# A change to a kernel

A Trainium2 kernel in Tile. Each change is traced through the code before it is run; then its result is given, and at the end why.

## The inputs

From the reference program:

~~~python
D_MODEL = 1024
BATCH = 1
SEQ = 256
DEPTH = 2
CHUNK = 64
Q_BLOCK = 128
HEAD_DIM = 64
FOX_HEADS = 8
FOX_DIM = FOX_HEADS * HEAD_DIM
GLA_HEADS = 4
GLA_DK = 64
GLA_DV = 128
GLA_QK = GLA_HEADS * GLA_DK
GLA_V = GLA_HEADS * GLA_DV
GLA_RANK = 16
GLA_TAU = 16.0
MIX_WIDTH = FOX_DIM + GLA_V
IN_COLS = 3 * FOX_DIM + FOX_HEADS + 2 * GLA_QK + 2 * GLA_V + GLA_RANK
S5_GROUP = 16
S5_GROUPS = D_MODEL // S5_GROUP
S5_STATE = 64
D_FF = 2816
N_EXPERTS = 8
TOP_K = 2
EXPERT_FF = 2816
N_EVEN = (DEPTH + 1) // 2
N_ODD = DEPTH // 2
EPS = 1e-6
DEPTH_2 = 1
CTX_LEN = 256
GRID_W = 64
N_MOD = 6
DA_HEADS = 8
DA_QK = 64
DA_V = 2 * DA_QK
DA_QK_COLS = DA_HEADS * 2 * DA_QK
DA_WIDTH = DA_HEADS * DA_V
ROPE_THETA = 10000.0
ROPE_FREQS = DA_QK // 4
RW_HEADS = 16
RW_HEAD = 64
RW_WIDTH = RW_HEADS * RW_HEAD
RW_W_LORA = 64
RW_A_LORA = 64
RW_G_LORA = 128
RW_SHIFT_CH = 3 * RW_WIDTH + RW_W_LORA + RW_A_LORA + RW_G_LORA
RW_LN_EPS = 64e-5
L2_EPS = 1e-12
N_BRANCH = 2
PEER_HEADS = 8
def setup_inputs(seed=0):
    out = dict(first_inputs(seed))
    for name, value in second_inputs(seed + 1).items():
        if name != "x":
            out[name + "_2"] = value
    return out
def setup_inputs(seed=0):
    import zlib
    import numpy as np
    out = dict(_drawn_inputs(seed))
    spreads = {}
    factors = {'e_gla_b2': 7.483,
     'e_gla_norm': 3.203,
     'o_norm_mix': 4.398,
     'o_mod_mix_b': 3.004,
     'o_lam_re': 64.0,
     'o_b_re': 2.898,
     'o_c_im': 2.9,
     'b_mod_2': 2.897,
     'norm1_g_2': 4.469,
     'q_norm_g_2': 8.0,
     'k_norm_g_2': 8.0,
     'diff_out_g_2': 39.144,
     'rw_w_up_2': 22.558,
     'rw_a_up_2': 4.417,
     'rw_ln_g_2': 55.464,
     'rw_ln_b_2': 64.0,
     'norm2_g_2': 23.744,
     'diff_lambda_2': 2.7,
     'rw_k_a_2': 2.767}
    for name, (base, spread) in spreads.items():
        noise = np.random.default_rng([zlib.crc32(name.encode()), seed]).standard_normal(out[name].shape)
        drawn = base * np.exp(spread * noise) if base else spread * noise
        out[name] = jnp.asarray(drawn.astype(out[name].dtype))
    for name, factor in factors.items():
        out[name] = (out[name] * factor).astype(out[name].dtype)
    return out
~~~

## The kernel

This version passes the check below. Parts that the changes do not touch are left out, as marked.

~~~python
import math
from contextlib import ExitStack
import numpy as np
import concourse.bass as bass
import concourse.tile as tile
from concourse import mybir
F32, F32R = mybir.dt.float32, mybir.dt.float32r
U32 = mybir.dt.uint32
I32 = mybir.dt.int32
AF = mybir.ActivationFunctionType
OP = mybir.AluOpType
AX = mybir.AxisListType
PSUM, DRAM = bass.MemoryType.PSUM, bass.MemoryType.DRAM
T = 256
D = 1024
KT = 8
EPS = 1e-6
NEG = -1.0e30
FT = 22
UNITS = (6, 4, 3, 3, 3, 2, 2, 2)
NSLOT = 32 * sum(UNITS)
PARTS = []
for _r in range(8):
    _s, _u = 32 * sum(UNITS[:_r]), UNITS[_r]
    for _n in (4, 2, 1):
        while _u >= _n:
# ... lines 27 to 32 stand in the diff
    v = np.asarray(v, np.float32).reshape(-1)
    return np.ascontiguousarray(v.reshape(-1, 128).T)
def xlay(x):
    return np.ascontiguousarray(x.T.reshape(-1, 128, x.shape[0]).transpose(1, 0, 2))
def wlay(w, g=256):
    k, n = w.shape
    return np.ascontiguousarray(w.reshape(k // 128, 128, n // g, g).transpose(2, 1, 0, 3))
def host(inp):
    g = {k: np.asarray(v) for k, v in inp.items()}
    A = {}
    pv = {}
    A["x"] = xlay(g["x"][0])
    eye = np.eye(128, dtype=np.float32)
    A["ident"] = eye
    s = np.arange(128)
    A["cmask"] = np.where(s[None, :] <= s[:, None], 0.0, NEG).astype(np.float32)
    oh = np.zeros((128, 8 * 128), np.float32)
    for h in range(8):
        oh[32 + h, h * 128:(h + 1) * 128] = 1.0
    A["onehot8"] = oh[32:40]
    lm = np.zeros((128, 8, 128), np.uint32)
    for i, L in enumerate((64, 32, 16, 8, 4, 2, 1)):
        blk = s // (2 * L)
        up = (s // L) % 2
        lm[:, i, :] = (blk[:, None] == blk[None, :]) & (up[:, None] == 0) & (up[None, :] == 1)
    lm[:, 7, :] = np.eye(128)
    A["lmask"] = lm
    mw = np.concatenate([wlay(g[n][0]) for n in ("e_mod_mix_w", "e_mod_ffn_w", "o_mod_mix_w", "o_mod_ffn_w", "w_mod_2")])
    A["mods"] = mw.reshape(18, 4, 128, 4, 2, 256).transpose(0, 3, 2, 1, 4, 5)
    pv["modb"] = np.concatenate([cols(g[n]) for n in ("e_mod_mix_b", "e_mod_ffn_b", "o_mod_mix_b", "o_mod_ffn_b", "b_mod_2")], 1)
    pv["c"] = cols(g["c"])
    pv["c2"] = cols(g["c_2"])
    pv["cctx"] = cols(g["c_ctx_2"])
    for n in ("e_norm_mix", "e_norm_ffn", "o_norm_mix", "o_norm_ffn", "final_norm", "norm1_g_2", "norm2_g_2"):
        pv[n] = cols(g[n])
    w = g["e_w_in"][0]
    fq, fk, fv, ff, gq, gk, gv, gg, glr = np.split(w, np.cumsum([512, 512, 512, 8, 256, 256, 512, 512]), axis=1)
    small = np.zeros((1024, 64), np.float32)
    small[:, 0:16] = glr
    small[:, 32:40] = ff
    A["e_small"] = wlay(small, 64)[0]
    A["e_in"] = wlay(np.concatenate([fq, fk, fv, gq, gk, gv, gg], axis=1))
    fb = np.zeros((128, 1), np.float32)
    fb[32:40, 0] = g["e_fox_fb"][0]
    pv["fox_fb"] = fb
    A["gla_w2"] = g["e_gla_w2"][0]
    pv["gla_b2"] = cols(g["e_gla_b2"])
    pv["gla_norm"] = cols(g["e_gla_norm"])
    A["e_o"] = wlay(g["e_w_o"][0])
    A["e_gu"] = np.concatenate([wlay(g["e_ffn_gate"][0], 128), wlay(g["e_ffn_up"][0], 128)], axis=3)
    A["e_dn"] = g["e_ffn_down"][0].reshape(11, 2, 128, 1024).transpose(0, 2, 1, 3)
    A["s5_in"] = wlay(g["o_w_in"][0])
    A["s5_glu"] = wlay(g["o_w_glu"][0])
    A["s5_o"] = wlay(g["o_w_o"][0])
    def stl(v):
        return np.ascontiguousarray(v.reshape(32, 128).T)
    lr, li = g["o_lam_re"][0], g["o_lam_im"][0]
    ldt = g["o_log_dt"][0]
    pv["s5_lr"], pv["s5_li"] = stl(lr), stl(li)
    pv["s5_dt"] = stl(np.repeat(ldt[:, None], 64, axis=1))
    pv["s5_dtc"] = np.repeat(ldt, 16).reshape(8, 128).T
    pv["d_skip"] = cols(g["o_d_skip"])
    def chl(v):
        return np.repeat(v.reshape(8, 8, 64), 16, axis=1).transpose(1, 0, 2)
    A["s5_lamc"] = np.stack([chl(lr), chl(li)], axis=1)
    A["s5_bc"] = np.stack([g[n][0].transpose(0, 2, 1).reshape(8, 128, 64).transpose(1, 0, 2) for n in ("o_b_re", "o_b_im")], axis=1)
    A["s5_bs"] = np.stack([g[n][0].reshape(32, 128, 16).transpose(1, 0, 2) for n in ("o_b_re", "o_b_im")], axis=1)
    A["s5_cs"] = np.stack([g[n][0].transpose(0, 2, 1).reshape(32, 128, 16).transpose(1, 0, 2) for n in ("o_c_re", "o_c_im")], axis=1)
    pv["par16"] = np.stack([(s // 16) % 2 == 0, (s // 16) % 2 == 1], axis=1).astype(np.float32)
    pv["par64"] = np.stack([s < 64, s >= 64], axis=1).astype(np.float32)
# ... lines 103 to 107 left out
    pv["caps"] = np.tile(np.array([32 * u for u in UNITS], np.float32), (128, 1))
    pv["offs"] = np.tile(np.array([32 * sum(UNITS[:r]) for r in range(8)], np.float32), (128, 1))
    pv["tiebrk"] = np.tile(7.0 - np.arange(8, dtype=np.float32), (128, 1))
    pv["rowslot"] = np.stack([s0 + s % n for _, s0, n in PARTS], axis=1).astype(np.float32)
    A["iotas"] = np.tile(np.arange(NSLOT, dtype=np.float32), (128, 1))
# ... lines 113 to 164 left out
    off, parts, o = {}, [], 0
    for n, v in pv.items():
        off[n] = (o, v.shape[1])
        o += v.shape[1]
        parts.append(v)
    A["pv"] = np.concatenate(parts, axis=1)
# ... lines 171 to 176 left out
class Slots:
    def __init__(self, parts, cols=slice(None)):
        self.parts, self.cols = parts, cols
        self.each = parts[0].hi.shape[1]
    def __getitem__(self, i):
        if isinstance(i[1], slice):
            return Slots(self.parts, i[2])
        c = i[2] if len(i) > 2 else self.cols
        return self.parts[i[1] // self.each][:, i[1] % self.each, c]
class K:
    def __init__(self, ctx, tc, A, off, out, stop=None):
        self.ctx, self.tc, self.nc, self.A, self.off, self.out, self.stop = ctx, tc, tc.nc, A, off, out, stop
        self.P = ctx.enter_context(tc.tile_pool(name="persist", bufs=1))
# ... lines 190 to 195 left out
        return self.ps[bank or self.bank].tile([128, 512], F32, tag="b", name=f"{name}{self.n}")
    def banks(self, c, **n):
        self.ps = {b: c.enter_context(self.tc.tile_pool(name=f"psum_{b}{self.n}", bufs=k, space=PSUM)) for b, k in n.items()}
        self.bank = next(iter(n))
        self.nt = c.enter_context(self.tc.tile_pool(name=f"norm{self.n}", bufs=1, side="right"))
    def wslot(self, src, shape=(128, 8, 256)):
        self.n += 1
        t = self.W.tile([128, 2048], F32, tag="w", name=f"w{self.n}")
        size = int(np.prod(shape[1:]))
        v = t[:, :size]
        if len(shape) == 3:
            v = v.rearrange("p (a b) -> p a b", a=shape[1])
        self.nc.sync.dma_start(v, src)
        return v
    def const(self, name, shape, dt=F32):
        t = self.P.tile(list(shape), dt, name="c_" + name)
# ... lines 212 to 216 left out
    def setup(self):
        nc, P = self.nc, self.P
        self.pv = self.const("pv", [128, sum(n for _, n in self.off.values())])
# ... lines 220 to 229 left out
        self.mod = P.tile([128, 144], F32, name="mod")
        self.modc = P.tile([128, 48], F32, name="modc")
    def conds(self, p):
        nc = self.nc
        sc = p.tile([128, 24], F32, name="silu_c")
        o = self.off["c"][0]
        nc.scalar.activation(sc, self.pv[:, o:o + 24], AF.Silu)
        self.c1 = p.tile([128, KT, 32], F32, name="c1")
        nc.vector.tensor_copy(self.c1, sc[:, 0:8].rearrange("p (k o) -> p k o", o=1).to_broadcast([128, KT, 32]))
        self.c2 = p.tile([128, KT, 32], F32, name="c2")
        nc.vector.tensor_copy(self.c2[:, :, 0:16], sc[:, 8:16].rearrange("p (k o) -> p k o", o=1).to_broadcast([128, KT, 16]))
        nc.vector.tensor_copy(self.c2[:, :, 16:32], sc[:, 16:24].rearrange("p (k o) -> p k o", o=1).to_broadcast([128, KT, 16]))
    def mods(self, g0, g1, later=True):
        nc = self.nc
        ob = self.off["modb"][0]
        for g in range(g0, g1):
            second = g >= 12
            c = self.c2 if second else self.c1
            ps = self.psum("mod")
# ... lines 249 to 262 left out
            nc.vector.tensor_add(self.mod[:, 8 * g:8 * g + 8].rearrange("p (j i) -> p j i", i=2), v[:, :, :, 0], b)
# ... lines 264 to 269 left out
    def modscale(self, norm, scale, name):
        t = self.P.tile([128, KT], F32, tag="modscale", name=name, bufs=2)
        self.nc.vector.scalar_tensor_tensor(t, scale, 1.0, self.pvec(norm), op0=OP.add, op1=OP.mult)
        return t
    def rstd(self, ps, n=T, scale=1.0, eps=None, name="rs"):
# ... lines 275 to 278 left out
        nc.scalar.activation(t[:, :n], ps, AF.Sqrt, bias=self.eps if eps is None else eps, scale=scale)
        nc.vector.reciprocal(t[:, :n], t[:, :n])
        return t[:, :n]
    def norm(self, x, scale, shift, out, gain=None, eps=None):
# ... lines 283 to 285 left out
        ps = self.psum("ms")
        for k in range(KT):
            sq = self.nt.tile([128, T], F32, tag="sq", name=f"sq{n}_{k}", bufs=4)
            nc.scalar.activation(sq, x[:, k], AF.Square, scale=1.0 if gain is None else gain[:, k:k + 1])
            nc.tensor.matmul(ps[:, :T], self.ones_d, sq, start=k == 0, stop=k == KT - 1)
        r = self.rstd(ps[:, :T], eps=eps)
        for k in range(KT):
# ... lines 293 to 295 left out
            if shift is None:
                nc.scalar.activation(o, t, AF.Copy, scale=scale[:, k:k + 1])
            else:
                nc.scalar.activation(o, t, AF.Identity, scale=scale[:, k:k + 1], bias=shift[:, k:k + 1])
            if isinstance(out, Pair):
                self.split(o, out[:, k])
        return out
    def pair(self, p, shape, name, tags=(None, None), **kw):
        return Pair(*(p.tile(shape, F32R, name=name + n, **({"tag": t} if t else {}), **kw) for n, t in zip("hl", tags)))
    def mm(self, ps, w, h, start, stop, **kw):
        mm = self.nc.tensor.matmul
        if isinstance(h, Pair):
            mm(ps, w.hi, h.hi, start=start, stop=False, **kw)
            mm(ps, w.hi, h.lo, start=False, stop=False, **kw)
            mm(ps, w.lo, h.hi, start=False, stop=stop, **kw)
        elif isinstance(w, Pair):
            mm(ps, w.hi, h, start=start, stop=False, **kw)
            mm(ps, w.lo, h, start=False, stop=stop, **kw)
        else:
            mm(ps, w, h, start=start, stop=stop, **kw)
    def wT(self, ps, w, h, kt=KT):
        for k in range(kt):
            self.mm(ps, w[:, k], h[:, k], k == 0, k == kt - 1)
    def split(self, x, out, eng=None):
        self.nc.scalar.copy(out.hi, x)
        (eng or self.nc.vector).tensor_sub(out.lo, x, out.hi)
        return out
    def split_k(self, x, out):
        for k in range(x.shape[1]):
            self.split(x[:, k], out[:, k])
        return out
    def wpair(self, src, eng=None):
        _, a, b = src.shape
        n, m = min(a, self.load // b), min(a, 512 // b)
        parts = []
        for i in range(0, a, n):
# ... lines 332 to 334 left out
            for j in range(0, n, m):
                o = self.pair(self.Wh, [128, m, b], f"w{self.n}{j}", ("wh", "wl"))
                parts.append(self.split(w[:, j:j + m], o, eng))
        return Slots(parts)
# ... lines 339 to 348 left out
    def logsig(self, pool, z, name):
        nc = self.nc
        a = pool.tile(list(z.shape), F32, tag="lsa_" + name, name="lsa_" + name)
        return a
    def layer0_mix(self):
        nc, tc, A = self.nc, self.tc, self.A
        self.mods(0, 2, False)
        mod = self.mod
        sc = self.modscale("e_norm_mix", mod[:, 8:16], "sc0")
        with ExitStack() as c:
# ... lines 359 to 367 left out
            h = self.norm(self.x, sc, mod[:, 0:8], self.pair(p, [128, KT, T], "h0"))
# ... lines 369 to 374 left out
            nc.scalar.activation(lg[r, 0], ps[r, :T], AF.Identity, bias=self.pvec("fox_fb")[r])
# ... lines 376 to 379 left out
            nc.scalar.activation(lg[r, 1], lg[r, 1], AF.Ln, bias=1.0)
# ... lines 381 to 386 left out
            for m in range(2):
                pg = self.psum("la")
                nc.tensor.matmul(pg[:, :T], w2[:, 128 * m:128 * m + 128], glr, start=True, stop=True)
                nc.scalar.activation(la[:, m], pg[:, :T], AF.Identity, bias=self.pvec("gla_b2", m))
            nc.vector.scalar_tensor_tensor(t0, la, -1.0, la, op0=OP.mult, op1=OP.min)
            nc.scalar.activation(t0, t0, AF.Exp)
            nc.scalar.activation(t0, t0, AF.Ln, bias=1.0)
# ... lines 394 to 400 left out
            for s in range(2):
                ws = self.wpair(ein[s])
                for m in range(2):
                    ps = self.psum("fq")
                    self.wT(ps[:, :T], ws[:, :, 128 * m:128 * m + 128], h)
                    nc.scalar.activation(fq[:, 2 * s + m], ps[:, :T], AF.Copy, scale=0.125)
# ... lines 407 to 426 left out
            for m in range(2):
                ps = self.psum("gq")
                self.wT(ps[:, :T], ws[:, :, 128 * m:128 * m + 128], h)
                nc.scalar.activation(gq[:, m], ps[:, :T], AF.Copy, scale=0.125)
# ... lines 431 to 445 left out
            mix = self.split_k(mix, self.pair(p, [128, KT, T], "mix"))
            self.resid(mix, A["e_o"], mod[:, 16:24])
    def tokmajor(self, out, h, srcs):
        for s, src in enumerate(srcs):
            ws = self.wpair(src)
            for t in range(2):
                ps = self.psum("tm")
                for k in range(KT):
                    self.mm(ps[:, :256], h[:, k, 128 * t:128 * t + 128], ws[:, k, :], k == 0, k == KT - 1)
                self.nc.vector.tensor_copy(out[:, t, 256 * s:256 * s + 256], ps[:, :256])
    def fox_head(self, tp, hd, fq, fk, fv, lg, oneh, cmask, mix):
        nc = self.nc
        hp, o = hd // 2, 64 * (hd % 2)
        pt = self.psum("pT")
        for qt in range(2):
# ... lines 461 to 463 left out
            nc.tensor.matmul(s[:, :nk], fq[o:o + 64, hp, q0:q0 + 128], fk[o:o + 64, hp, :nk], start=True, stop=False)
# ... lines 465 to 469 left out
            nc.scalar.activation(e[:, :nk], s[:, :nk], AF.Exp, bias=nm[:, 0:1], accum_out=nm[:, 1:2])
# ... lines 471 to 480 left out
        nc.scalar.copy(mix[o:o + 64, hp, :], po[o:o + 64, :256])
    def gla(self, p, tp, gq, gk, gv, gg, b, lmask, mix):
# ... lines 483 to 525 left out
        for hp in range(2):
            ps = self.psum("go")
            for j in range(2):
                hd = 2 * hp + j
                v0, v1 = (gv[:, t, 128 * hd:128 * hd + 128] for t in range(2))
                nc.tensor.matmul(ps[:, 256 * j:256 * j + 128], v0, ad[:, j, hp], start=True, stop=True)
                nc.tensor.matmul(ps[:, 256 * j + 128:256 * j + 256], v0, ao[:, j, hp], start=True, stop=False)
                nc.tensor.matmul(ps[:, 256 * j + 128:256 * j + 256], v1, ad[:, j, 2 + hp], start=False, stop=True)
            nc.vector.tensor_copy(o_[:, 2 * hp:2 * hp + 2], ps.rearrange("p (h t) -> p h t", h=2))
            nc.scalar.activation(sq[:, 2 * hp:2 * hp + 2], o_[:, 2 * hp:2 * hp + 2], AF.Square)
            pm = self.psum("gm")
            nc.tensor.matmul(pm, ones_v, sq[:, 2 * hp:2 * hp + 2], start=True, stop=True)
            r = self.rstd(pm, 512)
            nc.vector.tensor_mul(o_[:, 2 * hp:2 * hp + 2], o_[:, 2 * hp:2 * hp + 2], r.rearrange("p (h t) -> p h t", h=2))
            nc.vector.scalar_tensor_tensor(mix[:, 4 + 2 * hp:6 + 2 * hp], o_[:, 2 * hp:2 * hp + 2], self.pvec("gla_norm", 0),
                                           gg[:, 2 * hp:2 * hp + 2], op0=OP.mult, op1=OP.mult)
    def layer0_ffn(self):
        nc, tc, A, mod = self.nc, self.tc, self.A, self.mod
        sc = self.modscale("e_norm_ffn", mod[:, 32:40], "sc1")
        with ExitStack() as c:
            p = c.enter_context(tc.tile_pool(name="ffn", bufs=1))
            tp = c.enter_context(tc.tile_pool(name="ffnt", bufs=2))
            h = self.norm(self.x, sc, mod[:, 24:32], self.pair(p, [128, KT, T], "h1"))
# ... lines 549 to 551 left out
            for f2 in range(FT // 2):
# ... lines 553 to 555 left out
                g = self.split_k(g, self.pair(tp, [128, 2, T], f"gp{f2}", ("gh", "gl")))
                ws = self.wpair(A["e_dn"][f2].rearrange("p a (b c) -> p (a b) c", b=2))
                for a in range(2):
                    for m in range(KT):
                        self.mm(accs[m // 2][:, T * (m % 2):T * (m % 2) + T], ws[:, 2 * a + m // 4, 128 * (m % 4):128 * (m % 4) + 128], g[:, a],
# ... lines 561 to 564 left out
            assert next(tables, None) is None
            for m in range(KT):
                nc.vector.scalar_tensor_tensor(self.x[:, m], accs[m // 2][:, T * (m % 2):T * (m % 2) + T], mod[:, 40 + m:41 + m], self.x[:, m],
                                               op0=OP.mult, op1=OP.add)
    def swiglu(self, tp, ws, h, out):
        nc = self.nc
        self.n += 1
        ps = self.psum("gu")
# ... lines 573 to 577 left out
    def s5_a(self, p, lr, li, dt, n, name):
# ... lines 579 to 593 left out
        nc.scalar.activation(co, t1, AF.Sin, bias=self.halfpi)
# ... lines 595 to 617 left out
    def s5_tables(self, p):
# ... lines 619 to 628 left out
        with tc.tile_pool(name="s5pre", bufs=1) as q:
# ... lines 630 to 651 left out
        with tc.tile_pool(name="s5pre2", bufs=1) as q:
# ... lines 653 to 694 left out
            tb = self.s5t
# ... lines 696 to 699 left out
            v.memset(tb[:, :, 0, 0:1], 1.0)
            v.memset(tb[:, :, 1, 0:1], 0.0)
            tmp = q.tile([128, 32, 64], F32, tag="big", name="tmp64")
            for i in range(7):
                n = 1 << i
                self.cmul(nc.gpsimd if i > 4 else v, tb[:, :, 0, n:2 * n], tb[:, :, 1, n:2 * n], tb[:, :, 0, 0:n], tb[:, :, 1, 0:n],
# ... lines 706 to 708 left out
    def layer1_mix(self):
        nc, tc, A, mod = self.nc, self.tc, self.A, self.mod
        v = nc.vector
        sc = self.modscale("o_norm_mix", mod[:, 56:64], "sc2")
        with ExitStack() as c:
            p = c.enter_context(tc.tile_pool(name="s5", bufs=1))
            tp = c.enter_context(tc.tile_pool(name="s5t", bufs=2))
            h = self.norm(self.x, sc, mod[:, 48:56], self.pair(p, [128, KT, T], "h2", ("hh", "hl")))
# ... lines 717 to 727 left out
            for t8 in range(8):
                py = self.psum("y")
                nc.tensor.matmul(py[:, :128], self.s5k[:, t8], u2[:, t8, 0], start=True, stop=False, skip_group_check=True)
                for hb in range(2):
# ... lines 732 to 741 left out
                    for r in range(2):
                        tb = self.s5t[:, i0 + r]
# ... lines 744 to 747 left out
                        v.tensor_mul(p1, tb, ev[:, 0:1].to_broadcast([128, 2, 128]))
                        v.tensor_mul(p2, tb, ev[:, 1:2].to_broadcast([128, 2, 128]))
# ... lines 750 to 755 left out
                        v.tensor_mul(p1, tb, z[:, 0:1].to_broadcast([128, 2, 128]))
                        nc.gpsimd.tensor_mul(p2, tb, z[:, 1:2].to_broadcast([128, 2, 128]))
# ... lines 758 to 772 left out
            yg = self.pair(p, [128, KT, T], "yg", ("u", "yl"))
            yh = self.split_k(y, self.pair(p, [128, KT, T], "yp", ("hh", "hl")))
            for s in range(4):
                ws = self.wpair(A["s5_glu"][s])
                for m in range(2):
# ... lines 778 to 782 left out
                    self.split(sg, yg[:, 2 * s + m])
            nc.scalar.activation(tp.tile([128, 1], F32, name="table"), sg[:, 0:1], AF.Sqrt, bias=self.eps, scale=0.0)
            self.resid(yg, A["s5_o"], mod[:, 64:72], then=self.route_begin())
    def route_begin(self):
        nc, v, mod = self.nc, self.nc.vector, self.mod
        sc = self.moe_sc = self.modscale("o_norm_ffn", mod[:, 80:88], "sc3")
        rt = self.pvec("router").rearrange("p (k e) -> p k e", k=8)
        rw = self.P.tile([128, KT, 8], F32, name="rw")
        v.tensor_mul(rw, rt, sc.rearrange("p (k o) -> p k o", o=1).to_broadcast([128, KT, 8]))
        ps = self.psum("rc")
        for k in range(KT):
            nc.tensor.matmul(ps[:, :8], mod[:, 72 + k:73 + k].to_broadcast([128, 128]), rt[:, k], start=k == 0, stop=k == KT - 1)
        rc = self.P.tile([128, 8], F32, name="rc")
        v.tensor_copy(rc, ps[:, :8])
        ps = self.psum("lg")
# ... lines 798 to 800 left out
        def part(k):
# ... lines 802 to 805 left out
            sqs.append(sq)
# ... lines 807 to 813 left out
    def route(self, p, q, sc, sh, ht):
# ... lines 815 to 818 left out
        slot = q.tile([128, 2, 2, 8], F32, name="slot")
        tok = p.tile([128, 2, 4], F32, name="tok")
        io = self.pvec("iota8")
        xf = q.tile([128, 2, 16], F32, name="xf")
        ps, xt, rc = self.routed
        lg2 = ps[:, :32].rearrange("p (t e) -> p t e", t=2)
        rs = q.tile([128, 2, 1], F32, name="rst")
        nc.scalar.activation(rs, lg2[:, :, 8:9], AF.Sqrt, bias=self.eps)
# ... lines 827 to 831 left out
            v.scalar_tensor_tensor(lg, lg2[:, t, :8], rs[:, t], rc, op0=OP.mult, op1=OP.add)
            v.max(out=mx[:, t], in_=lg)
            v.max_index(out=ix[:, t], in_max=mx[:, t], in_values=lg)
        v.tensor_copy(xf[:, :, 0:2], ix[:, :, 0:2])
        for t in range(2):
            v.tensor_tensor(sel[:, t], io.rearrange("p (o e) -> p o e", o=1).to_broadcast([128, 2, 8]),
                            xf[:, t, 0:2].rearrange("p (c o) -> p c o", o=1).to_broadcast([128, 2, 8]), op=OP.is_equal)
        both = q.tile([128, 2, 8], F32, name="both")
        v.tensor_add(both, sel[:, :, 0], sel[:, :, 1])
        pos = self.psum("pos")
        num = self.psum("num")
        nc.tensor.matmul(num[:, :8], self.ones[:, :128], both[:, 0], start=True, stop=False)
        nc.tensor.matmul(num[:, :8], self.ones[:, :128], both[:, 1], start=False, stop=True)
        nc.tensor.matmul(pos[:, 0:8], self.before, both[:, 0], start=True, stop=True)
        nc.tensor.matmul(pos[:, 8:16], self.before, both[:, 1], start=True, stop=False)
        nc.tensor.matmul(pos[:, 8:16], self.ones[:, :128], both[:, 0], start=False, stop=True)
        key = q.tile([128, 8], F32, name="key")
        v.scalar_tensor_tensor(key, num[:, :8], 8.0, self.pvec("tiebrk"), op0=OP.mult, op1=OP.add)
        def row(a):
            return a.rearrange("p (o e) -> p o e", o=1).to_broadcast([128, 8, 8])
        def col(a):
            return a.rearrange("p (e o) -> p e o", o=1).to_broadcast([128, 8, 8])
        w8 = q.tile([128, 8, 8], F32, name="w8")
        r8 = q.tile([128, 5, 8], F32, name="r8")
        rank, perm, base, cap = (r8[:, i] for i in range(4))
        v.tensor_tensor(w8, row(key), col(key), op=OP.is_gt)
        v.tensor_reduce(rank, w8, axis=AX.X, op=OP.add)
        v.tensor_tensor(w8, row(rank), col(io), op=OP.is_equal)
        v.tensor_mul(w8, w8, row(io))
        order = p.tile([128, 16], I32, name="order")
        v.tensor_reduce(perm, w8, axis=AX.X, op=OP.add)
        v.tensor_copy(order[:, 0:8], perm)
        w9 = q.tile([128, 8, 8], F32, name="w9")
        v.tensor_tensor(w9, row(io), col(rank), op=OP.is_equal)
        v.tensor_mul(w8, w9, row(self.pvec("offs")))
        v.tensor_reduce(base, w8, axis=AX.X, op=OP.add)
        v.tensor_mul(w8, w9, row(self.pvec("caps")))
        v.tensor_reduce(cap, w8, axis=AX.X, op=OP.add)
        v.tensor_tensor(cap, num[:, :8], cap, op=OP.is_gt)
        v.tensor_reduce(r8[:, 4, 0:1], cap, axis=AX.X, op=OP.max)
        v.tensor_copy(order[:, 8:9], r8[:, 4, 0:1])
        for t in range(2):
            v.tensor_tensor(both[:, t], pos[:, 8 * t:8 * t + 8], base, op=OP.add)
            v.tensor_mul(slot[:, t], sel[:, t], both[:, t:t + 1].to_broadcast([128, 2, 8]))
        v.tensor_reduce(tok[:, :, 0:2], slot, axis=AX.X, op=OP.add)
        for t in range(2):
            for j in range(2):
                xp = xt[t][j]
                o = ht[:, t, 512 * j:512 * j + 512]
                hn = q.tile([128, 512], F32, name=f"hn{t}{j}")
                nc.scalar.activation(hn, xp, AF.Copy, scale=rs[:, t])
                self.split(hn, o, nc.gpsimd)
        for t in range(2):
            x, o = xf[:, t], sel[:, t]
            v.tensor_sub(x[:, 8:9], mx[:, t, 1:2], mx[:, t, 0:1])
            nc.scalar.activation(x[:, 8:9], x[:, 8:9], AF.Exp)
            v.tensor_scalar(x[:, 9:10], x[:, 8:9], 1.0, None, op0=OP.add)
            v.reciprocal(tok[:, t, 2:3], x[:, 9:10])
            v.tensor_mul(tok[:, t, 3:4], x[:, 8:9], tok[:, t, 2:3])
            lg = q.tile([128, 8], F32, name=f"lgg{t}")
            v.tensor_scalar(lg, o[:, 0], tok[:, t, 2:3], None, op0=OP.mult)
            v.scalar_tensor_tensor(gates[:, t], o[:, 1], tok[:, t, 3:4], lg, op0=OP.mult, op1=OP.add)
        return gates, tok, order
    def layer1_moe(self, cb):
        nc, tc, A, mod = self.nc, self.tc, self.A, self.mod
        v = nc.vector
        sc = self.moe_sc
        with ExitStack() as c:
            p = c.enter_context(tc.tile_pool(name="moe", bufs=1))
# ... lines 901 to 907 stand in the diff
                    q = c2.enter_context(tc.tile_pool(name="moer", bufs=1))
                    self.before = q.tile([128, 128], F32, name="before")
                    nc.sync.dma_start(self.before, A["before"])
                    iot = q.tile([128, NSLOT], F32, name="iotas")
                    nc.sync.dma_start(iot, A["iotas"])
                    ht = self.pair(q, [128, 2, D], "ht")
                    gates, tok, order = self.route(p, q, sc, mod[:, 72:80], ht)
                    oh = q.tile([128, 2, NSLOT], F32R, name="oh")
# ... lines 916 to 932 stand in the diff
                            nc.tensor.matmul(ps[:, 128 * t:128 * t + 128], tok[:, t, i:i + 1].to_broadcast([128, 128]), self.ident, start=True, stop=True)
                        nc.scalar.copy(tb[:, i], ps[:, :T])
                    cb.close()
                    self.banks(cb, b=8)
# ... lines 937 to 950 stand in the diff
            self.n += 1
            nc.tensor.transpose(ps[:, 256:256 + rows], sg[:rows], self.ident[:rows, :rows])
            gt = tp.tile([128, 128], F32, tag="gt", name=f"mgt{self.n}")
            v.tensor_copy(gt[:, :rows], ps[:, 256:256 + rows])
            yield
            for hf in range(2):
# ... lines 957 to 962 stand in the diff
                self.n += 1
                cw = tp.tile([128, 2, T], F32, tag="cw", name=f"mcw{self.n}", bufs=1)
                gs = tp.tile([128, 1], F32, tag="gs", name=f"mgs{self.n}")
                rs = self.pvec("rowslot", PARTS.index((r, s0, n)))
                for j in range(2):
                    v.scalar_tensor_tensor(cw[:, j], tb[:, j], rs, tb[:, 2 + j], op0=OP.is_equal, op1=OP.mult)
                v.tensor_reduce(gs, cw, axis=AX.XY, op=OP.add)
                cb = tp.tile([128, T], F32R, tag="cb", name=f"mcb{self.n}")
                v.tensor_scalar(cw[:, 0], tb[:, 0], rs, None, op0=OP.is_equal)
                v.scalar_tensor_tensor(cb, tb[:, 1], rs, cw[:, 0], op0=OP.is_equal, op1=OP.add)
                y = tp.tile([128, D], F32, tag="y", name=f"my{self.n}")
                nc.scalar.activation(y[:, :512], ya[0], AF.Copy, scale=gs)
                v.tensor_scalar(y[:, 512:], ya[1], gs, None, op0=OP.mult)
                ys.append((self.split(y, self.pair(tp, [128, D], f"myp{self.n}", ("yh", "yl"))), cb))
            yield
            yield
            for m2 in range(4):
                ps = self.psum("mc")
                for j in range(2):
                    m = 2 * m2 + j
                    for i, (y, cb) in enumerate(ys):
                        self.mm(ps[:, T * j:T * j + T], y[:, 128 * m:128 * m + 128], cb, i == 0, i == len(ys) - 1)
                op(acc[:, 2 * m2:2 * m2 + 2], *([acc[:, 2 * m2:2 * m2 + 2]] if op == v.tensor_add else []), ps.rearrange("p (j t) -> p j t", j=2))
                yield
        late, tail = iter(()), iter(())
        live, regs = {}, {}
        acc_op = v.tensor_copy
        for r, g0 in TURN:
            parts = [q for q in PARTS if q[0] == r]
            if g0 == 0:
                regs[r] = nc.sync.value_load(order[0:1, r:r + 1], min_val=0, max_val=7)
                live[r] = [[self.psum("ya"), self.psum("yb")] for _ in parts]
            g0 *= 4
            nf = min(4, FT - g0)
            gu, dn = [], []
            for i in range(nf):
                self.n += 1
                w = wp.tile([128, KT, 256], F32, tag="w", name=f"mg{self.n}")
                nc.sync.dma_start(w, A["m_gu"][bass.ds(regs[r], 1), g0 + i].rearrange("a p k c -> p (a k) c"))
                gu.append(w)
                if i % 2:
                    w = wp.tile([128, 2, D], F32, tag="w", name=f"md{self.n}")
                    nc.sync.dma_start(w, A["m_dn"][bass.ds(regs[r], 1), (g0 + i) // 2].rearrange("a p k c -> p (a k) c"))
                    dn += [w[:, 0], w[:, 1]]
            for (_, s0, n), ya in zip(parts, live[r]):
                nt = min(128 // n, nf)
                for f0 in range(0, nf, nt):
                    self.n += 1
                    rows = n * nt
                    ps = self.psum("mg")
                    for k in range(KT):
                        if k == KT // 2:
# ... lines 1015 to 1021 stand in the diff
                    next(late, None)
                    late = second(ps, sg, rows, n, nt, ya, dn[f0:f0 + nt], g0 + f0)
            if g0 + nf == FT:
                for _ in late:
                    pass
                for _ in tail:
                    pass
                tail = combine(parts, live.pop(r), acc_op)
                acc_op = v.tensor_add
        for _ in tail:
            pass
    def moe_general(self, sc, gates, acc):
        nc, tc, A = self.nc, self.tc, self.A
        v = nc.vector
        v.memset(acc, 0.0)
        with tc.tile_pool(name="mgenh", bufs=1) as p:
            h = self.norm(self.x, sc, self.mod[:, 72:80], p.tile([128, KT, T], F32, name="h3"))
            self.moe_each(h, gates, acc)
    def moe_each(self, h, gates, acc):
        nc, tc, A = self.nc, self.tc, self.A
        v = nc.vector
        with tc.For_i(0, 8, 1) as e, tc.tile_pool(name="mgenw", bufs=4) as self.W, tc.tile_pool(name="mgen", bufs=1) as p, tc.tile_pool(name="mgent", bufs=2) as tp:
            gc = p.tile([128, 2, 1], F32, name="gcol")
            v.tensor_copy(gc, gates[:, :, bass.ds(e, 1)])
            ps = self.psum("gb")
            for t in range(2):
                nc.tensor.matmul(ps[:, 128 * t:128 * t + 128], gc[:, t].to_broadcast([128, 128]), self.ident, start=True, stop=True)
            gb = p.tile([128, T], F32, name="gball")
            v.tensor_copy(gb, ps[:, :T])
            g = p.tile([128, FT, T], F32, name="ggen")
            for f in range(FT):
                self.n += 1
                ws = self.wslot(A["m_gu"][bass.ds(e, 1), f].rearrange("a p k c -> p (a k) c"))
                self.swiglu(tp, ws, h, g[:, f])
                v.tensor_mul(g[:, f], g[:, f], gb)
            accs = [self.psum("ga") for _ in range(4)]
            for f2 in range(FT // 2):
                ws = self.wslot(A["m_dn"][bass.ds(e, 1), f2].rearrange("a p k c -> p (a k) c"), (128, 2, 1024))
                for a in range(2):
                    for m in range(KT):
                        nc.tensor.matmul(accs[m // 2][:, T * (m % 2):T * (m % 2) + T], ws[:, a, 128 * m:128 * m + 128], g[:, 2 * f2 + a],
                                         start=f2 + a == 0 and m % 2 == 0, stop=f2 == FT // 2 - 1 and a == 1, skip_group_check=True)
            for i in range(4):
                v.tensor_add(acc[:, 2 * i:2 * i + 2], acc[:, 2 * i:2 * i + 2], accs[i].rearrange("p (j t) -> p j t", j=2))
    def ctx_norm(self, p):
        scx = self.modscale("norm1_g_2", self.modc[:, 8:16], "sc5")
        h = p.tile([128, KT, T], F32, name="ctx")
        self.nc.sync.dma_start(h, self.A["ctx"])
        self.norm(h, scx, self.modc[:, 0:8], h)
        self.hc = self.dram.tile([128, KT, T], F32, name="hc")
        self.nc.sync.dma_start(self.hc, h)
    def layer2_mix(self):
        nc, tc, A, mod = self.nc, self.tc, self.A, self.mod
        m2 = mod[:, 96:144]
        with ExitStack() as c:
            p = c.enter_context(tc.tile_pool(name="l2", bufs=1))
            self.bd = p.tile([128, 128], F32, name="bd")
            nc.sync.dma_start(self.bd, A["bd64"])
            h2 = self.pair(p, [128, KT, 2 * T], "h2")
            with ExitStack() as c2:
                self.banks(c2, b=8)
                t = c2.enter_context(tc.tile_pool(name="ctx", bufs=1))
                ctx = t.tile([128, KT, T], F32, name="ctx")
                nc.sync.dma_start(ctx, self.hc)
                for k in range(KT):
                    self.split(ctx[:, k], h2[:, k, :T], nc.gpsimd)
                gf = self.pvec("final_norm")
                gs = t.tile([128, 3, KT], F32, name="gains")
                nc.vector.tensor_mul(gs[:, 0], gf, gf)
                nc.scalar.activation(gs[:, 0], gs[:, 0], AF.Sqrt, bias=self.eps)
# ... lines 1092 to 1102 left out
            with ExitStack() as c2:
                self.banks(c2, a=2, i=1, r=2, d=2, k=1)
                self.W = c2.enter_context(tc.tile_pool(name="weights2", bufs=2))
                self.load = 512
                self.Wh = c2.enter_context(tc.tile_pool(name="weights2h", bufs=4))
                self.bank = "a"
                self.rwkv_setup(c2, h2)
                self.diff_setup(c2)
# ... lines 1111 to 1127 left out
                def gates(i):
                    for t in (2 * i, 2 * i + 1) if i >= 0 else ():
# ... lines 1130 to 1132 left out
                        nc.scalar.activation(sg, ps[:, :T], AF.Tanh, scale=0.5)
# ... lines 1134 to 1136 left out
            with ExitStack() as c2:
                self.banks(c2, b=8)
                nc.sync.dma_start(self.x, xd)
                self.W = c2.enter_context(tc.tile_pool(name="weights3", bufs=6))
                self.Wh = c2.enter_context(tc.tile_pool(name="weights3h", bufs=10))
                self.load = 1024
                self.merge(c2, sz, oa, ob, m2[:, 16:24])
# ... lines 1144 to 1160 left out
        ps = self.psum("lam")
# ... lines 1162 to 1165 left out
    def diff_qk(self, w, h, n, gain, rot, out):
        nc = self.nc
        v_ = nc.vector
        tp = self.dt
        u = self.n
        ps = self.psum("qk")
# ... lines 1172 to 1176 left out
        r = self.rstd(pn[:, :n], n, scale=1.0 / 64)
# ... lines 1178 to 1184 left out
    def diff_head(self, hd, h2, oa):
        nc, A = self.nc, self.A
        v_ = nc.vector
        tp = self.dt
# ... lines 1189 to 1194 left out
        ps = self.psum("v")
# ... lines 1196 to 1198 left out
        ps = self.psum("v")
# ... lines 1200 to 1204 left out
        for qt in range(2):
            st = tp.tile([128, 8], F32, tag="st", name=f"dst{hd}{qt}", bufs=2)
            es = []
            for m in range(2):
# ... lines 1209 to 1213 left out
                nc.scalar.activation(e, ps, AF.Exp, bias=st[:, m:m + 1], accum_out=st[:, 2 + m:3 + m])
                es.append(e)
# ... lines 1216 to 1224 left out
            pTs.append(pT)
# ... lines 1226 to 1233 left out
        r = self.rstd(pn[:, :T], scale=1.0 / 128)
# ... lines 1235 to 1237 left out
    def shift(self, ps, j, out):
# ... lines 1239 to 1241 left out
        nc.scalar.activation(out, ps, AF.Copy, scale=w[1])
        nc.vector.scalar_tensor_tensor(out[:, :, 1:], ps[:, :, :T - 1], w[0], out[:, :, 1:], op0=OP.mult, op1=OP.add)
        nc.vector.scalar_tensor_tensor(out[:, :, :T - 1], ps[:, :, 1:], w[2], out[:, :, :T - 1], op0=OP.mult, op1=OP.add)
    def rwkv_setup(self, c, h2):
# ... lines 1246 to 1249 left out
        def cst(name, shape):
            t = p.tile(shape, F32, name="r_" + name)
# ... lines 1252 to 1271 left out
        ps = self.psum("lw")
# ... lines 1273 to 1276 left out
        ps = self.psum("gd")
        self.wT(ps[:, :T], self.w2(49), h2[:, :, T:])
        self.shift(ps[:, None, :T], 25, self.sgd)
        nc.scalar.activation(self.sgd, self.sgd, AF.Tanh, scale=0.5)
        v_.tensor_scalar(self.sgd, self.sgd, 0.5, 0.5, op0=OP.mult, op1=OP.add)
    def rw_scores(self, i, h2):
# ... lines 1283 to 1285 left out
        p, tp = self.rp, self.rt
# ... lines 1287 to 1296 left out
        def decays(d):
# ... lines 1298 to 1303 left out
            nc.scalar.activation(sg, pw, AF.Tanh, bias=self.hb[:, 8 * d + i:8 * d + i + 1], scale=0.5)
            nc.scalar.activation(a, pa, AF.Tanh, bias=self.hb[:, 16 + 8 * d + i:17 + 8 * d + i], scale=0.5)
# ... lines 1306 to 1311 left out
            nc.scalar.activation(sg, sg, AF.Exp, scale=-c0)
            nc.scalar.activation(E3, Pi[:, T:], AF.Exp, scale=-c0)
            ends = Pi.rearrange("p (s c t) -> p s c t", s=2, t=64)
            for o in range(2):
                rr = slice(64 * o, 64 * o + 64)
                nc.scalar.activation(WC[rr, d, o].rearrange("p (s c) -> p s c", s=2), (ends[:, :, ::-1, 0] if d else ends[:, :, :, 63])[rr], AF.Exp, scale=-c0)
            nc.scalar.activation(Pi, Pi, AF.Exp, scale=c0)
# ... lines 1319 to 1325 left out
        ps = self.psum("kn")
# ... lines 1327 to 1335 left out
        for d in range(2):
# ... lines 1337 to 1339 left out
            def fl(x, s=None):
                x = x.rearrange("p (s t) -> p s t", t=T) if len(x.shape) == 2 else x
# ... lines 1342 to 1365 left out
            for c2 in range(2):
                ps = self.psum("mc")
                for c in range(2):
                    nc.tensor.matmul(ps[:, 256 * c:256 * c + 256], BK[:, 4 + 2 * c2 + c].rearrange("p a t -> p (a t)"), zz[:, 1:3, 2 * c2 + c], start=True, stop=True)
                pv = ps.rearrange("p (c m o t) -> p m c o t", c=2, m=2, o=2)
                for m, dst in enumerate((MA[:, d, :, 4 + 2 * c2:6 + 2 * c2], MR[:, d, :, 2 * c2:2 * c2 + 2])):
# ... lines 1372 to 1380 left out
        ps = self.psum("bo")
# ... lines 1382 to 1384 left out
        ps = self.psum("gu")
# ... lines 1386 to 1388 left out
    def rw_chain(self, i, st, TT, ob):
# ... lines 1390 to 1392 left out
        p, tp = self.rp, self.rt
# ... lines 1394 to 1397 left out
        for c in range(8):
# ... lines 1399 to 1421 left out
            nc.scalar.activation(UV[0:64], ps[:64, :256].rearrange("p (d x) -> p d x", d=2), AF.Copy, scale=-1.0)
# ... lines 1423 to 1447 left out
        ps = self.psum("mu")
# ... lines 1449 to 1451 left out
        ps = self.psum("var")
        nc.tensor.matmul(ps[:, :T], self.bd, yt[:, 1], start=True, stop=True)
        rs = self.rstd(ps[:, :T], eps=self.lneps[:, 0:1], scale=1.0 / 64)
# ... lines 1455 to 1459 left out
    def rw_inverse(self, i, M):
# ... lines 1461 to 1467 left out
        ps = self.psum("ga")
# ... lines 1469 to 1489 left out
        for g in range(4):
            ps = self.psum("tb")
# ... lines 1492 to 1495 left out
        ps = self.psum("tc")
# ... lines 1497 to 1503 left out
        nc.scalar.activation(T0, pv, AF.Copy, scale=ev[:64])
        v_.tensor_scalar(T2[:, :, 16:32], pv[:32], od[:32], None, op0=OP.mult)
        ps = self.psum("p1")
# ... lines 1507 to 1510 left out
        nc.scalar.activation(P1[hb], ps[:64].rearrange("p (i t) -> p i t", i=32), AF.Copy, scale=od[:64])
# ... lines 1512 to 1515 left out
        ps = self.psum("p3")
# ... lines 1517 to 1519 left out
        for h in range(2):
            nc.scalar.activation(TT[half[h], :, 32 * h + 16:32 * h + 32][0:16], ps[32 * h:32 * h + 16].rearrange("p (i t) -> p i t", i=32), AF.Copy, scale=-1.0)
# ... lines 1522 to 1532 left out
    def merge(self, c, sz, oa, ob, gate):
        nc, tc, A = self.nc, self.tc, self.A
        p = c.enter_context(tc.tile_pool(name="mg", bufs=1))
        tp = c.enter_context(tc.tile_pool(name="mgt", bufs=2))
# ... lines 1537 to 1541 left out
        for b, src in enumerate((oa, ob)):
            br.append(self.pair(p, [128, KT, T], f"br{b}"))
            for k in range(0, KT, 2):
                t = tp.tile([128, 2, T], F32, tag="brr", name=f"brr{b}{k}")
                nc.sync.dma_start(t, src[:, k:k + 2])
                self.split(t, br[b][:, k:k + 2])
# ... lines 1548 to 1559 left out
        self.resid(self.split_k(m, self.pair(p, [128, KT, T], "mp")), A["w_out"], gate)
    def peer(self):
        nc, tc, A, mod = self.nc, self.tc, self.A, self.mod
        v_ = nc.vector
        m2 = mod[:, 96:144]
        sc = self.modscale("norm2_g_2", m2[:, 32:40], "sc6")
        HF = 64
        with ExitStack() as c:
# ... lines 1568 to 1571 left out
            h = self.norm(self.x, sc, m2[:, 24:32], self.pair(p, [128, KT, T], "h6"))
# ... lines 1573 to 1582 left out
            with ExitStack() as c2:
                self.W = c2.enter_context(tc.tile_pool(name="weights4", bufs=4))
                self.Wh = c2.enter_context(tc.tile_pool(name="weights4h", bufs=8))
                for hd in self.peer_route(c2, h, idx, iota):
# ... lines 1587 to 1594 left out
            with ExitStack() as c2:
                tp = c2.enter_context(tc.tile_pool(name="pet", bufs=3))
                self.bank = "a"
                def hots(t4, pool):
# ... lines 1599 to 1602 left out
                    for t in range(4):
# ... lines 1604 to 1607 left out
                        else:
                            nc.scalar.activation(o[:, 0, t], o[:, 0, t], AF.Copy, scale=w)
# ... lines 1610 to 1627 left out
            acc = [self.psum("acc") for _ in range(4)]
            def gated(i):
# ... lines 1630 to 1635 left out
                return self.split(a, self.pair(tp, [128, 2, T], f"ap{i}", ("ah", "al")))
            nxt = gated(0)
            for i in range(0, 128, 2):
                a, nxt = nxt, gated(i + 2) if i < 126 else None
                for j in range(2):
                    vs = self.wpair(A["v"][i + j].rearrange("p (a d) -> p a d", a=2))
                    for m in range(KT):
                        self.mm(acc[m // 2][:, T * (m % 2):T * (m % 2) + T], vs[:, m // 4, 128 * (m % 4):128 * (m % 4) + 128], a[:, j],
# ... lines 1644 to 1646 left out
            for m in range(KT):
                v_.scalar_tensor_tensor(xr[:, m], acc[m // 2][:, T * (m % 2):T * (m % 2) + T], m2[:, 40 + m:41 + m], xr[:, m], op0=OP.mult, op1=OP.add)
                nc.sync.dma_start(self.out[:, m], xr[:, m])
    def peer_route(self, c, h, idx, iota):
# ... lines 1651 to 1653 left out
        tp = c.enter_context(tc.tile_pool(name="prt", bufs=2))
# ... lines 1655 to 1660 left out
        for hd in range(8):
# ... lines 1662 to 1668 left out
            for t in range(2):
# ... lines 1670 to 1691 left out
                nc.scalar.activation(ts_, ts_, AF.Exp, bias=st[:, 0:1], accum_out=st[:, 1:2])
# ... lines 1693 to 1755 left out
def kernel(**inputs):
# ... lines 1757 to 1760 left out
    A = {n: nc.dram_tensor(n, a.shape, mybir.dt.from_np(a.dtype), kind="ExternalInput").ap() for n, a in arrays.items()}
# ... lines 1762 to 1767 left out
~~~

## The check

Each version is built for the chip and then run in the instruction-level simulator with its race detector on. The run must end, and the outputs must be finite and agree with the reference within bounds. A version can fail by a data race, a semaphore race, a deadlock, NaN or inf, wrong values, a read of memory that it has not written, or a refusal by the build. The simulator fills memory that was never written with NaN and refuses most reads of bytes that still belong to an earlier tile. Tile gives a tile its slot at its first write; tiles of one tag take their slots in the order in which the code first writes them, while other ready work may be reordered; a deadlock over slots is found when the kernel is built.

## Change 1, to the kernel above

~~~diff
--- before.py
+++ after.py
@@ -27,6 +27,9 @@
             PARTS.append((_r, _s, 32 * _n))
             _s += 32 * _n
             _u -= _n
+FULL = [q[1] for q in PARTS if q[2] == 128]
+REST = [q[1] for q in PARTS if q[2] < 128]
+assert FULL == [0, 192] and REST[0] == 128
 TURN = [(r, g) for a, b in ((0, 5), (0, 6)) for i in range(3) for r, g in ((a, i + 3 * (b - 5)), (b, 2 * i), (b, 2 * i + 1))]
 TURN += [(r, g) for g in range(6) for r in (1, 7)] + [(r, g) for r in (2, 3, 4) for g in range(6)]
 def cols(v):
@@ -901,7 +904,8 @@
             acc = p.tile([128, KT, T], F32, name="acc")
             with ExitStack() as c1:
                 b = c1.enter_context(tc.tile_pool(name="moeb", bufs=1))
-                xs = b.tile([128, KT, NSLOT], F32, name="xs")
+                xs = b.tile([128, KT, NSLOT - 256], F32, name="xs")
+                xp = self.pair(b, [128, KT, 2, 128], "xp")
                 tb = b.tile([128, 4, T], F32, name="tb")
                 wp = c1.enter_context(tc.tile_pool(name="moew", bufs=self.moe_bufs))
                 with ExitStack() as c2:
@@ -916,17 +920,19 @@
                     for t in range(2):
                         v.tensor_scalar(oh[:, t], iot, tok[:, t, 0:1], None, op0=OP.is_equal)
                         v.scalar_tensor_tensor(oh[:, t], iot, tok[:, t, 1:2], oh[:, t], op0=OP.is_equal, op1=OP.add)
-                    step = NSLOT // -(-NSLOT // 512)
-                    assert NSLOT % step == 0
-                    for s0 in range(0, NSLOT, step):
+                    for s0, step in ((0, 320), (320, NSLOT - 320)):
                         for k in range(KT):
                             ps = self.psum("xs")
                             for t in range(2):
                                 self.mm(ps[:, :step], ht[:, t, 128 * k:128 * k + 128], oh[:, t, s0:s0 + step], t == 0, t == 1)
+                            o = xs[:, k, 64:] if s0 else q.tile([128, 384], F32, tag="xfull", name=f"xf{k}", bufs=2)
                             if k % 2:
-                                nc.scalar.activation(xs[:, k, s0:s0 + step], ps[:, :step], AF.Identity, scale=sc[:, k:k + 1], bias=mod[:, 72 + k:73 + k])
+                                nc.scalar.activation(o[:, :step], ps[:, :step], AF.Identity, scale=sc[:, k:k + 1], bias=mod[:, 72 + k:73 + k])
                             else:
-                                v.tensor_scalar(xs[:, k, s0:s0 + step], ps[:, :step], sc[:, k:k + 1], mod[:, 72 + k:73 + k], op0=OP.mult, op1=OP.add)
+                                v.tensor_scalar(o[:, :step], ps[:, :step], sc[:, k:k + 1], mod[:, 72 + k:73 + k], op0=OP.mult, op1=OP.add)
+                            if s0 == 0:
+                                self.split(o.rearrange("p (a c) -> p a c", a=2)[:, :, :128], xp[:, k])
+                                nc.gpsimd.tensor_copy(xs[:, k, :64], o[:, 128:192])
                     for i in range(4):
                         ps = self.psum("tb")
                         for t in range(2):
@@ -937,14 +943,15 @@
                     self.ctx_norm(p)
                 with ExitStack() as c2:
                     tp = c2.enter_context(tc.tile_pool(name="moet", bufs=2))
-                    self.experts(wp, tp, xs, tb, order, acc)
+                    hp = c2.enter_context(tc.tile_pool(name="moeh", bufs=6))
+                    self.experts(wp, tp, hp, xs, xp, tb, order, acc)
             flag = nc.values_load(order[0:1, 8:9], min_val=0, max_val=1)
             with tc.If(flag > 0):
                 self.moe_general(sc, gates, acc)
             for m in range(KT):
                 v.scalar_tensor_tensor(self.x[:, m], acc[:, m], mod[:, 88 + m:89 + m], self.x[:, m], op0=OP.mult, op1=OP.add)
-    moe_bufs = 13
-    def experts(self, wp, tp, xs, tb, order, acc):
+    moe_bufs = 9
+    def experts(self, wp, tp, hp, xs, xp, tb, order, acc):
         nc, A = self.nc, self.A
         v = nc.vector
         def second(ps, sg, rows, n, nt, ya, dn, f):
@@ -957,6 +964,9 @@
                 for c in range(nt):
                     nc.tensor.matmul(ya[hf][n * c:n * c + n, :], gt[:, n * c:n * c + n], dn[c][:, 512 * hf:512 * hf + 512],
                                      start=f == 0, stop=f + c + 128 // n >= FT)
+        def halves(w):
+            self.n += 1
+            return self.split(w, self.pair(hp, [128, 2, 256], f"mh{self.n}", ("mh", "ml")))
         def combine(parts, live, op):
             ys = []
             for (r, s0, n), ya in zip(parts, live):
@@ -1015,7 +1025,13 @@
                             next(late, None)
                             next(tail, None)
                         for c in range(nt):
-                            nc.tensor.matmul(ps[n * c:n * c + n, :256], xs[:, k, s0:s0 + n], gu[f0 + c][:, k], start=k == 0, stop=k == KT - 1)
+                            if n == 128:
+                                if k % 2 == 0:
+                                    wh = halves(gu[f0][:, k:k + 2])
+                                self.mm(ps[:, :256], xp[:, k, FULL.index(s0)], wh[:, k % 2], k == 0, k == KT - 1)
+                            else:
+                                so = s0 - (128 if s0 < 192 else 256)
+                                nc.tensor.matmul(ps[n * c:n * c + n, :256], xs[:, k, so:so + n], gu[f0 + c][:, k], start=k == 0, stop=k == KT - 1)
                     sg = tp.tile([128, 128], F32, tag="sg", name=f"msg{self.n}")
                     nc.scalar.activation(sg[:rows], ps[:rows, :128], AF.Silu)
                     v.tensor_mul(sg[:rows], sg[:rows], ps[:rows, 128:256])
~~~

### Trace

1. The diff, hunk by hunk.
 - Constants `FULL` and `REST`, with a build-time assert on `PARTS`.
 - In pool `b`, `xs` shrinks from 800 to 544 columns and the F32R pair `xp` [128, 8, 2, 128] is added.
 - The gather loop goes from two steps of 400 to (0, 320) and (320, 480). A staging tile with tag `xfull` in `q` (2 slots) feeds `split` into `xp` and a GpSimd copy into `xs[:, k, :64]`.
 - A pool `moeh` with 6 buffers per tag is opened, and `experts` takes two more arguments.
 - `moe_bufs` goes from 13 to 9.
 - `halves` splits two k-slices of a weight tile into tags `mh` and `ml`.
 - The first expert matmul takes a three-term `mm` for parts of 128 rows and an offset `so` into `xs` otherwise.

2. Constants. For UNITS (6, 4, 3, 3, 3, 2, 2, 2), r=0 gives (0, 0, 128) and (0, 128, 64); r=1 gives (1, 192, 128). r=2, 3, 4 give 320/64 and 384/32, 416/64 and 480/32, 512/64 and 576/32; r=5, 6, 7 give 64 rows at 608, 672 and 736. NSLOT is 800. Hence `FULL == [0, 192]` and `REST[0] == 128`, and the assert holds.

3. Does every column of `xs` and `xp` get the slot it is later read as? With s0=0, k=0, `o` is a fresh [128, 384] tile and `o[:, :320]` is written. `o.rearrange("p (a c) -> p a c", a=2)[:, :, :128]` has c=192, so a=0 covers columns 0 to 127 and a=1 covers 192 to 319. These are exactly the two full parts, and `xp[:, k]` is [128, 2, 128], the same shape. `o[:, 128:192]` goes to `xs[:, k, :64]`, the 64-row part of r=0. Columns 320 to 383 stay unwritten, and neither read touches them.

4. The second pass: s0=320, step=480, `o = xs[:, k, 64:]` is 544-64 = 480 columns wide, and `o[:, :480]` fills it. The `if s0 == 0` guard skips the split. 480 fp32 columns are 1920 bytes, inside one 2 KiB bank. `oh[:, t, 320:800]` ends at NSLOT. All eight k on both passes are covered, the odd ones by ScalarE and the even ones by VectorE.

5. Reading offsets: `so = s0 - (128 if s0 < 192 else 256)`. s0=128 gives 0 to 64; 320 gives 64; 384 gives 128 to 160; 736 gives 480 to 544, the end of `xs`. s0=192 has n=128 and takes the other branch, where `FULL.index(192)` is 1, the a=1 half. No read leaves the tile.

6. Engines and operands. `split` does `nc.scalar.copy(out.hi, x)` and `tensor_sub(out.lo, x, out.hi)`: SBUF to SBUF, all starting at partition 0, so the two-quadrant case for VectorE does not arise. The GpSimd copy reads and writes SBUF only; the Trainium skill (PSUM) bars GpSimd from PSUM, and `o` is in SBUF. The F32R operands of the new matmul are written as F32R by the ScalarE copy and the VectorE subtraction.

7. Is a staging slot overwritten too early? `xfull` has two slots; k=2 takes k=0's slot once its readers (ScalarE copy, VectorE subtraction, GpSimd copy) are done. All three are accesses of a Tile tile, so the release depends on each of them. None waits for a later k, so neither a race nor a cycle follows.

8. The expert matmul for n=128: nt = min(1, nf) = 1, so c is only 0 and `gu[f0]` equals `gu[f0 + c]`. k=0 makes `wh` from slices 0 and 1; k=1 uses `wh[:, 1]`; k=4 makes a new one from 4 and 5; k=7 uses the second slice of 6 and 7. `mm` sees a Pair as `h` and issues hi·hi, hi·lo, lo·hi, with `start` only on the first of k=0 and `stop` only on the last of k=7. The output `ps[:, :256]` is the same region as before with 128 rows. Only lo·lo is dropped, a term of second order in the rounding error. Expert selection and `order` come from `route`, which the diff leaves alone.

9. Could the interleaved generators break this accumulation? At k=4, `next(late)` transposes into the earlier group's `ps` at columns 256 and up. That is another live PSUM tile, so another bank, and its `start` clears bits there only. The `ya` matmuls have their own banks. Bank counts are unchanged: r=0 holds four and its partner two, leaving two for the rotating `ps`.

10. `mh`/`ml` slots: a part uses four pairs per group, and six slots let the next group start. The first reuse, at the seventh pair, waits only for earlier splits and TensorE matmuls. At k=4, VectorE's `gt` copy stands before the next split and waits for a transpose, whose inputs precede it in code. All edges point backwards, so no cycle.

11. Can nine `w` slots deadlock? A full turn first-writes mg, mg, md, mg, mg, md, six slots. The earlier turn's `gu` tiles are released by matmuls already emitted. The pending `second` still holds `dn` tiles: one md when nt is 1 or 2, two md when nt=4. It finishes at the `next(late, None)` after the first group of the new turn, which needs at most mg 0 to 3. Those take five allocations including the md between them; 5 + 2 = 7, and with the last md, 8. Eight is within nine, so the sync queue never has to wait for a slot freed only behind itself. The last turn of an expert, nf=2, writes three and drains `late`.

12. Space, against a passing layout. During `experts`: `wp` falls by 4 × 8192 = 32768 bytes. `xs` falls from 25600 to 17408, a drop of 8192; `xp` adds 2 × 8 × 2 × 128 × 4 = 16384; `moeh` adds 2 × 6 × 2048 = 24576. The sum is -32768 - 8192 + 16384 + 24576 = 0 bytes, all multiples of 32. In the routing phase `xfull` adds 2 × 1536 = 3072 and the total falls by 21504. `ctx_norm` runs with 21504 less. Every phase stays at or below its former height.

13. Names: `halves` raises `self.n` before each pair, so `mh` names are unique; `msg`, read after the loop, follows fresh increments. `xf0` to `xf7` differ from `xf`. The `Pair` class lines are left out; indexing such as `h[:, k, 128 * t:...]` shows it takes tuple indices and gives pairs.

14. Weighing: the riskiest new access is the nine-slot weight ring with late `dn` reads, closed by the peak of eight. Next is the remapped `xs`, closed by offsets 0, 64 and 480 to 544. Space closes at exactly zero growth. No fault was found, so the forecast is that the version passes.

Verdict before the run: it passes the check (chance of passing: 88 in 100).

### Result

The version passed the check.

## Why change 1 passed

A near version deadlocked:

~~~text
DeadlockException: Deadlock detected!
Tile mg506_8223 (needed by I-8224, InstDMACopy from kernel.py::1013) is waiting for a slot of tag 'w' of pool 'moew' (bufs=9); all of that tag's slots are held by md473_7921, md483_7959, md504_8219, mg469_7903, mg474_7923, mg479_7941, mg503_8215, mg504_8217, mg505_8221.
Tile mh473h_7917 (needed by I-7919, InstTensorCopy from kernel.py::322) is waiting for a slot of tag 'mh' of pool 'moeh' (bufs=7); all of that tag's slots are held by mh465h_7887, mh466h_7891, mh467h_7895, mh468h_7899, mh470h_7905, mh471h_7909, mh472h_7913.
[cut]
~~~

From that version to this one (the hunks that bear on the fault; 4 others are left out):

~~~diff
--- before.py
+++ after.py
@@ -942,5 +944,5 @@
                 with ExitStack() as c2:
                     tp = c2.enter_context(tc.tile_pool(name="moet", bufs=2))
-                    hp = c2.enter_context(tc.tile_pool(name="moeh", bufs=7))
+                    hp = c2.enter_context(tc.tile_pool(name="moeh", bufs=6))
                     self.experts(wp, tp, hp, xs, xp, tb, order, acc)
             flag = nc.values_load(order[0:1, 8:9], min_val=0, max_val=1)
@@ -963,11 +965,7 @@
                     nc.tensor.matmul(ya[hf][n * c:n * c + n, :], gt[:, n * c:n * c + n], dn[c][:, 512 * hf:512 * hf + 512],
                                      start=f == 0, stop=f + c + 128 // n >= FT)
-        def halves(w, n):
-            m = 512 // n
-            parts = []
-            for i in range(0, w.shape[1], m):
-                self.n += 1
-                parts.append(self.split(w[:, i:i + m], self.pair(hp, [128, m, n], f"mh{self.n}", ("mh", "ml"))))
-            return Slots(parts)
+        def halves(w):
+            self.n += 1
+            return self.split(w, self.pair(hp, [128, 2, 256], f"mh{self.n}", ("mh", "ml")))
         def combine(parts, live, op):
             ys = []
@@ -1012,5 +1010,5 @@
                 w = wp.tile([128, KT, 256], F32, tag="w", name=f"mg{self.n}")
                 nc.sync.dma_start(w, A["m_gu"][bass.ds(regs[r], 1), g0 + i].rearrange("a p k c -> p (a k) c"))
-                gu.append(halves(w, 256) if r < FULL else w)
+                gu.append(w)
                 if i % 2:
                     w = wp.tile([128, 2, D], F32, tag="w", name=f"md{self.n}")
@@ -1028,6 +1026,11 @@
                             next(tail, None)
                         for c in range(nt):
-                            x = xp[:, k, s0:s0 + n] if r < FULL else xs[:, k, s0 - NFULL:s0 - NFULL + n]
-                            self.mm(ps[n * c:n * c + n, :256], x, gu[f0 + c][:, k], k == 0, k == KT - 1)
+                            if n == 128:
+                                if k % 2 == 0:
+                                    wh = halves(gu[f0][:, k:k + 2])
+                                self.mm(ps[:, :256], xp[:, k, FULL.index(s0)], wh[:, k % 2], k == 0, k == KT - 1)
+                            else:
+                                so = s0 - (128 if s0 < 192 else 256)
+                                nc.tensor.matmul(ps[n * c:n * c + n, :256], xs[:, k, so:so + n], gu[f0 + c][:, k], start=k == 0, stop=k == KT - 1)
                     sg = tp.tile([128, 128], F32, tag="sg", name=f"msg{self.n}")
                     nc.scalar.activation(sg[:rows], ps[:rows, :128], AF.Silu)
~~~

The place most at risk is the `moeh` ring: whether split weights are read before their slots are needed again. Here `wh = halves(gu[f0][:, k:k + 2])` makes one pair, and the two `self.mm` calls for that `k` and the next are its only readers outside `split`. The 64-row part of r=0 reads the raw `gu[f0 + c]`. Six slots therefore always free from earlier matmuls.

In the near version `gu.append(halves(w, 256) if r < FULL else w)` split each weight at load: four pairs per weight, sixteen per turn of four. For r=0 the 128-row part walks all four weights, then the 64-row part reads them again, so no pair is free until that second part. The 7 `mh` slots hold four pairs of the first weight (mh465h to mh468h) and three of the second (mh470h to mh472h); mh473h waits. The first part cannot pass its second weight without mh473, and the second part cannot start before the first. The partly split mg469 and the unsplit mg474 and mg479 then keep `w` slots, beside md473, md483 and four tiles of the next turn, so mg506 waits too.

The rule comes from the message and the code: a tile's slot returns only after its last access, here a read. The build found the cycle, so no program existed.

On a chip. No chip run of this version is shown, and a pass in the simulator leaves that open.

The trace in hindsight. The forecast was right. Step 10 decided it: four pairs per group, six slots, each reuse resting only on earlier splits and TensorE matmuls; step 11 closes the `w` ring at a peak of eight of nine. One clause of step 11 is false: "The earlier turn's `gu` tiles are released by matmuls already emitted". For r=1, whose only part has 128 rows, the `scalar.copy` and `tensor_sub` of `halves` are the only readers of `gu`; for r=0 they read it as well as the 64-row part's matmuls. The conclusion survives, since those splits are also emitted earlier. The pass settles the slot doubts of steps 7, 10 and 11 for the build, and that the pools of step 12 fit. Step 13 inferred how the left-out `Pair` class is indexed from printed uses of it.

To carry over. When weights are split into a small ring of tiles, count the pairs made before the last reader of the first one, including a second part that rereads the same weights, and compare that with the ring's slots.
